# A change to a kernel

A Trainium2 kernel in Tile for eight cores. Each change is traced through the code before it is run; then its result is given, and at the end why.

## The inputs

From the reference program:

~~~python
D_MODEL = 1024
BATCH = 1
SEQ = 512
DEPTH = 1
D_CONV = 1024
CONV_K = 31
D_RNN = 1280
LRU_HEADS = 16
LRU_BLOCK = D_RNN // LRU_HEADS
LRU_CONV_K = 4
LRU_C = 8.0
D_FF = ((int(math.ceil(8 * D_MODEL / 3)) + 255) // 256) * 256
IN_SPLITS = (2 * D_CONV, D_RNN, D_RNN, D_MODEL, D_MODEL)
D_IN = sum(IN_SPLITS)
EPS = 1e-6
kernel_name = "hybrid_conformer_conv_rglru_gated_block"
_drawn_inputs = setup_float32
def setup_float32(seed: int = 0) -> dict:
    key = jax.random.key(0)
    ks = jax.random.split(key, 32)
    f32 = jnp.float32
    L = DEPTH
    def nrm(k, shape, fan_in, scale=1.0):
        return jax.random.normal(k, shape, f32) * (scale * fan_in ** -0.5)
    def small(k, shape, s=0.02):
        return jax.random.normal(k, shape, f32) * s
    x = jax.random.normal(ks[0], (BATCH, SEQ, D_MODEL), f32)
    a0 = jax.random.uniform(ks[16], (L, D_RNN), f32, 0.9, 0.999)
    lru_lambda = jnp.log(a0) - jnp.log1p(-a0)
    return {
        "x": x,
        "norm1_g": 1.0 + small(ks[1], (L, D_MODEL)),
        "w_in": nrm(ks[2], (L, D_MODEL, D_IN), D_MODEL),
        "b_in": small(ks[3], (L, D_IN)),
        "conv_dw_w": nrm(ks[4], (L, CONV_K, D_CONV), CONV_K),
        "conv_dw_b": small(ks[5], (L, D_CONV)),
        "conv_ln_g": 1.0 + small(ks[6], (L, D_CONV)),
        "conv_ln_b": small(ks[7], (L, D_CONV)),
        "conv_w_out": nrm(ks[8], (L, D_CONV, D_MODEL), D_CONV),
        "conv_b_out": small(ks[9], (L, D_MODEL)),
        "lru_conv_w": nrm(ks[10], (L, LRU_CONV_K, D_RNN), LRU_CONV_K),
        "lru_conv_b": small(ks[11], (L, D_RNN)),
        "lru_wa": nrm(ks[12], (L, LRU_HEADS, LRU_BLOCK, LRU_BLOCK), LRU_BLOCK),
        "lru_ba": small(ks[13], (L, D_RNN)),
        "lru_wx": nrm(ks[14], (L, LRU_HEADS, LRU_BLOCK, LRU_BLOCK), LRU_BLOCK),
        "lru_bx": small(ks[15], (L, D_RNN)),
        "lru_lambda": lru_lambda,
        "lru_w_out": nrm(ks[17], (L, D_RNN, D_MODEL), D_RNN),
        "w_mix_out": nrm(ks[18], (L, D_MODEL, D_MODEL), D_MODEL),
        "norm2_g": 1.0 + small(ks[19], (L, D_MODEL)),
        "ffn_w1": nrm(ks[20], (L, D_MODEL, D_FF), D_MODEL),
        "ffn_w3": nrm(ks[21], (L, D_MODEL, D_FF), D_MODEL),
        "ffn_w2": nrm(ks[22], (L, D_FF, D_MODEL), D_FF),
        "norm_f_g": 1.0 + small(ks[23], (D_MODEL,)),
    }
def setup_float32(seed=0):
    import zlib
    import numpy as np
    out = dict(_drawn_inputs(seed))
    spreads = {}
    factors = {'norm1_g': 5.179,
     'b_in': 2.971,
     'conv_dw_b': 16.362,
     'conv_ln_g': 40.078,
     'conv_ln_b': 42.212,
     'conv_b_out': 30.379,
     'lru_conv_b': 11.073,
     'lru_ba': 41.321,
     'lru_bx': 35.742,
     'norm2_g': 16.303,
     'norm_f_g': 24.489}
    for name, (base, spread) in spreads.items():
        noise = np.random.default_rng([zlib.crc32(name.encode()), seed]).standard_normal(out[name].shape)
        drawn = base * np.exp(spread * noise) if base else spread * noise
        out[name] = __import__('jax').numpy.asarray(drawn.astype(out[name].dtype))
    for name, factor in factors.items():
        out[name] = (out[name] * factor).astype(out[name].dtype)
    return out
def setup_inputs():
    return {k: jnp.asarray(v).astype(jnp.bfloat16) for k, v in setup_float32(0).items()}
~~~

## The kernel

This version passes the check below. Lines that stand in the diff are not repeated here, as marked.

~~~python
from concourse import bass, mybir
from concourse.masks import make_identity
AF = mybir.ActivationFunctionType
ALU = mybir.AluOpType
BF = mybir.dt.bfloat16
F32 = mybir.dt.float32
EIGHT = ("core_a", "core_b", "hbm")
GROUPS = [list(range(8))]
EPS = 1e-6
def input_shard_spec():
    return {
        "conv_dw_w": (None, None, EIGHT),
        "conv_dw_b": (None, EIGHT),
        "lru_conv_w": (None, None, EIGHT),
        "lru_conv_b": (None, EIGHT),
        "lru_wa": (None, EIGHT, None, None),
        "lru_wx": (None, EIGHT, None, None),
        "lru_ba": (None, EIGHT),
        "lru_bx": (None, EIGHT),
        "lru_lambda": (None, EIGHT),
        "ffn_w1": (None, None, EIGHT),
        "ffn_w3": (None, None, EIGHT),
        "ffn_w2": (None, EIGHT, None),
    }
def bc(ap, dim, n):
    a = ap.unsqueeze(dim)
    shape = list(a.shape)
    shape[dim] = n
    return a.broadcast_to(shape)
def kernel(tc, ins, outs):
    nc = tc.nc
    out = outs[0]
    from contextlib import ExitStack
# ... lines 34 to 44 stand in the diff
            return PS.tile(list(shape), dt, name="ps", tag="ps")
# ... lines 46 to 58 stand in the diff
        nsem = [0]
        def a2a(dst, src):
            s = cc.sems[nsem[0]]
            nsem[0] += 1
            inc = cc.remote_dma_broadcast_einops(dst, src, remote_sem=s, rearrange="R p S f -> S p R f")
            cc.wait_inc(s, inc, acquire=[dst])
        def ag(dst, src):
            s = cc.sems[nsem[0]]
# ... lines 67 to 96 stand in the diff
        mwv = ins["w_mix_out"][0].rearrange("(k p) c -> p k c", p=128)
# ... lines 98 to 108 stand in the diff
        for t, (o, n) in zip(w2, FT):
            nc.sync.dma_start(out=t[:], in_=ins["ffn_w2"][0, o:o + n, :])
        gF = sb([128, 512], BF, "gF")
        for h in range(2):
            nc.sync.dma_start(
# ... lines 114 to 153 stand in the diff
            c = sb([w, n], F32, name)
            nc.vector.tensor_copy(out=c[:], in_=t[:])
            return c
        ss = [sb([128, 1], F32, f"ss{i}") for i in range(4)]
# ... lines 158 to 214 stand in the diff
            in0=bc(sdel[:], 1, 32),
# ... lines 216 to 319 stand in the diff
        nc.vector.scalar_tensor_tensor(out=var[:], in0=ps_sq[:, 0:64], scalar=1.0 / 1024, in1=mu[:], op0=ALU.mult,
# ... lines 321 to 364 stand in the diff
        rstd = sb([128, 64], F32, "rstd")
# ... lines 366 to 428 stand in the diff
~~~

## The check

Each version is built for the chip and then run in the instruction-level simulator with its race detector on. The run must end, and the outputs must be finite and agree with the reference within bounds. A version can fail by a data race, a semaphore race, a deadlock, NaN or inf, wrong values, a read of memory that it has not written, or a refusal by the build. The simulator fills memory that was never written with NaN and refuses most reads of bytes that still belong to an earlier tile. Tile gives a tile its slot at its first write; tiles of one tag take their slots in the order in which the code first writes them, while other ready work may be reordered; a deadlock over slots is found when the kernel is built. The race detector takes semaphore waits and drains, with what follows from them, as order. Queue order serves between TensorE's matmuls and transposes, except in the row-tile case below; on another engine it does not order a compute instruction's write after an earlier compute instruction's read, whatever the distance. It also counts as data races, when nothing orders them, two engines on one PSUM bank and 32-partition quadrant, reads included; two matmuls from different row tiles of one tiling mode into one bank and quadrant; and two Pool instructions in which different Q7 cores both read or both write the same 16 partitions, the cores being counted from each operand's start partition. A wait on an engine's compute instruction covers its earlier compute instructions. Most reads of SBUF or PSUM bytes last written under another tensor's name are refused, padding included.

## Change 1, to the kernel above

~~~diff
--- before.py
+++ after.py
@@ -34,11 +34,15 @@
     with ExitStack() as es:
         es.enter_context(nc.allow_low_precision("bf16 activations"))
         es.enter_context(nc.allow_non_contiguous_dma("weight slices"))
+        es.enter_context(tc.manual_schedule(engines={mybir.EngineType.PE, mybir.EngineType.Activation}))
         P = es.enter_context(tc.sbuf_pool(name="sb", bufs=1))
         PS = es.enter_context(tc.psum_pool(name="ps", bufs=8))
-        reuse = dict(snd_f0="T", snd_f1="A", s1_0="junk0", s1_1="junk1", xc="x0", s1_2="x1", gel="x2", snd_h="x3",
-                     hs="w_rx", tha="w_a", snd_g="w_g", jo="hT0", snd_o="hT1", s3_0="hT2", s3_1="hT3", s3_2="hT4",
-                     fT0="hT5", fT1="hT6", fT2="hT7")
+        reuse = dict(hs="junk0", gel0="junk1", gel1="thg", snd_h0="s8a", snd_h1="s8b",
+                     xc="x0", xg="hT0", xn="hT1", un="hT2", ma="hT3", mb="hT4", squ="hT5", sqx="hT6", x2r="hT7",
+                     s1_0="x0", s1_1="x1", s1_2="x2", s3_0="hT0", s3_1="hT1", s3_2="hT2", sl_0="hT3", sl_1="hT4",
+                     sl_2="s8a", fT0="a_sb", fT1="u2", fT2="s8b", snd_f0="T0", snd_f1="T1", snd_f2="A0",
+                     jo="hT5", snd_o="hT1", th00="x0", th01="x1", th10="x2", th11="x3", A20="U", tha="y0",
+                     snd_g="y1")
         def sb(shape, dt, name):
             return P.tile(shape, dt, name=name, tag=reuse.get(name, name))
         def ps(shape=(128, 512), dt=F32):
@@ -46,13 +50,14 @@
         def mm(o, l, r, start, stop, **kw):
             nc.tensor.matmul(o, lhsT=l, rhs=r, start=start, stop=stop, skip_group_check=True, **kw)
         rcv_g = sb([128, 8, 2, 64], BF, "rcv_g")
-        rcv_h = sb([80, 8, 2, 64], BF, "rcv_h")
+        rcv_h = [sb([80, 8, 64], BF, f"rcv_h{h}") for h in range(2)]
         rcv_u = sb([128, 8, 64], BF, "rcv_u")
-        rcv_x = [sb([128, 8, 4, 64], BF, f"rcv_x{i}") for i in range(2)]
+        rcv_x = [sb([128, 8, 2, 64], BF, f"rcv_x{i}") for i in range(4)]
         rcv_r = sb([128, 8, 64], F32, "rcv_r")
-        rcv_f = [sb([128, 8, 256], BF, f"rcv_f{i}") for i in range(2)]
-        rcv_o = sb([128, 8, 512], BF, "rcv_o")
-        shared = [rcv_g, rcv_h, rcv_u, *rcv_x, rcv_r, *rcv_f, rcv_o]
+        NP = ((0, 256), (256, 128), (384, 128))
+        rcv_f = [sb([128, 8, n], BF, f"rcv_f{i}") for i, (o, n) in enumerate(NP)]
+        rcv_o = [sb([128, 8, 256], BF, f"rcv_o{i}") for i in range(2)]
+        shared = [rcv_g, *rcv_h, rcv_u, *rcv_x, rcv_r, *rcv_f, *rcv_o]
         cc = es.enter_context(
             tc.collective(replica_groups=GROUPS, shared_outs=[t[:] for t in shared], sems=len(shared))
         )
@@ -67,30 +72,62 @@
             nsem[0] += 1
             inc = cc.remote_dma_broadcast_einops(dst, src, remote_sem=s, repeat="R p f -> S p R f")
             cc.wait_inc(s, inc, acquire=[dst])
-        pid = nc.sync.partition_id()
+        r1 = sb([8, 128], BF, "r1")
+        nc.scalar.dma_start(out=r1[:], in_=ins["norm1_g"][0].rearrange("(k p) -> k p", p=128))
+        rA = sb([14, 80], BF, "rA")
+        rB = sb([6, 80], BF, "rB")
+        nc.scalar.dma_start(out=rA[4:12, :], in_=ins["lru_conv_w"][0].rearrange("k (h p) -> (k h) p", p=80))
+        nc.scalar.dma_start(out=rA[12:14, :], in_=ins["lru_conv_b"][0].rearrange("(h p) -> h p", p=80))
+        rC = sb([34, 128], BF, "rC")
+        rD = sb([26, 128], BF, "rD")
         x_sb = [sb([128, 1024], BF, f"x{i}") for i in range(4)]
         for i in range(4):
             nc.sync.dma_start(out=x_sb[i][:], in_=ins["x"][0, i * 128:(i + 1) * 128, :])
-        w_in = ins["w_in"][0].rearrange("(k p) c -> p k c", p=128)
-        def win(off, per, name):
-            t = sb([128, 8, per], BF, name)
-            nc.sync.dma_start(out=t[:], in_=w_in[:, :, bass.ds(pid * per + off, per)])
-            return t
-        w_rx = win(2048, 160, "w_rx")
-        w_a = win(0, 128, "w_a")
-        w_g = win(1024, 128, "w_g")
+        ident = sb([128, 128], BF, "ident")
+        make_identity(nc, ident[:])
+        U = sb([128, 4, 540], BF, "U")
+        nc.gpsimd.memset(U[:, :, 0:32], 0.0)
+        zp = [sb([80, 515], BF, f"zp{h}") for h in range(2)]
+        for h in range(2):
+            nc.gpsimd.memset(zp[h][:, 0:3], 0.0)
+        pg = nc.gpsimd.partition_id()
+        b_in = ins["b_in"]
+        for j, c in ((0, 2048), (2, 3328)):
+            nc.gpsimd.dma_start(out=rA[j:j + 2, :],
+                                in_=b_in[0, bass.ds(pg * 160 + c, 160)].rearrange("(h p) -> h p", p=80))
+        for o, n in ((4, "lru_lambda"), (0, "lru_ba"), (2, "lru_bx")):
+            nc.gpsimd.dma_start(out=rB[o:o + 2, :], in_=ins[n][0].rearrange("(h p) -> h p", p=80))
         wab = [sb([80, 2, 80], BF, n) for n in ("lwa", "lwx")]
         for t, n in zip(wab, ("lru_wa", "lru_wx")):
             nc.gpsimd.dma_start(out=t[:], in_=ins[n][0].rearrange("h i j -> i h j"))
-        w_rg = win(3328, 160, "w_rg")
-        w_ga = win(4608, 128, "w_ga")
-        w_gb = win(5632, 128, "w_gb")
+        nc.gpsimd.dma_start(out=rC[0:31, :], in_=ins["conv_dw_w"][0])
+        nc.gpsimd.dma_start(out=rC[31:32, :], in_=ins["conv_dw_b"][:, :])
+        for j, c in ((32, 0), (33, 1024)):
+            nc.gpsimd.dma_start(out=rC[j:j + 1, :], in_=b_in[:, bass.ds(pg * 128 + c, 128)])
+        nc.gpsimd.dma_start(out=rD[0:2, :], in_=b_in[0, bass.ds(pg * 256 + 4608, 256)].rearrange("(b p) -> b p", p=128))
+        for o, n in ((2, "conv_ln_g"), (10, "conv_ln_b"), (18, "norm2_g")):
+            nc.gpsimd.dma_start(out=rD[o:o + 8, :], in_=ins[n][0].rearrange("(k p) -> k p", p=128))
+        pid = nc.sync.partition_id()
+        w_in = ins["w_in"][0].rearrange("(k p) c -> p k c", p=128)
+        def win(off, per, name, pieces):
+            t = sb([128, 8, per], BF, name)
+            n = 8 // pieces
+            for i in range(pieces):
+                nc.sync.dma_start(out=t[:, i * n:(i + 1) * n, :],
+                                  in_=w_in[:, i * n:(i + 1) * n, bass.ds(pid * per + off, per)])
+            return t
+        w_rx = win(2048, 160, "w_rx", 2)
+        w_a = win(0, 128, "w_a", 2)
+        w_g = win(1024, 128, "w_g", 2)
+        w_rg = win(3328, 160, "w_rg", 2)
+        w_gab = win(4608, 256, "w_gab", 2)
         x_own = sb([64, 1024], BF, "x_own")
         nc.sync.dma_start(out=x_own[:], in_=ins["x"][0, bass.ds(pid * 64, 64), :])
         lw = sb([80, 16, 1024], BF, "lw")
-        lwv = ins["lru_w_out"][0].rearrange("(h p) c -> p h c", p=80)
-        for i in range(4):
-            nc.sync.dma_start(out=lw[:, i * 4:(i + 1) * 4, :], in_=lwv[:, i * 4:(i + 1) * 4, :])
+        lwv = ins["lru_w_out"][0].rearrange("(r h p) c -> p h r c", p=80, h=2)
+        for h in range(2):
+            for i in range(2):
+                nc.sync.dma_start(out=lw[:, h * 8 + i * 4:h * 8 + i * 4 + 4, :], in_=lwv[:, h, i * 4:(i + 1) * 4, :])
         cw = sb([128, 8, 1024], BF, "cw")
         cwv = ins["conv_w_out"][0].rearrange("(k p) c -> p k c", p=128)
         mw = sb([128, 8, 1024], BF, "mw")
@@ -98,11 +135,13 @@
         for t, v in ((cw, cwv), (mw, mwv)):
             for i in range(4):
                 nc.sync.dma_start(out=t[:, i * 2:(i + 1) * 2, :], in_=v[:, i * 2:(i + 1) * 2, :])
+        bout = sb([1, 1024], BF, "bout")
+        nc.sync.dma_start(out=bout[:], in_=ins["conv_b_out"][:, :])
         w1 = sb([128, 8, 352], BF, "w1")
         w3 = sb([128, 8, 352], BF, "w3")
-        for t, n in ((w1, "ffn_w1"), (w3, "ffn_w3")):
-            v = ins[n][0].rearrange("(k p) c -> p k c", p=128)
-            for i in range(2):
+        for i in range(2):
+            for t, n in ((w1, "ffn_w1"), (w3, "ffn_w3")):
+                v = ins[n][0].rearrange("(k p) c -> p k c", p=128)
                 nc.sync.dma_start(out=t[:, i * 4:(i + 1) * 4, :], in_=v[:, i * 4:(i + 1) * 4, :])
         FT = ((0, 128), (128, 128), (256, 96))
         w2 = [sb([n, 1024], BF, f"w2_{i}") for i, (o, n) in enumerate(FT)]
@@ -114,40 +153,14 @@
                 out=gF[h * 64:(h + 1) * 64, :],
                 in_=bc(ins["norm_f_g"][h * 512:(h + 1) * 512], 0, 64),
             )
-        bout = sb([1, 1024], BF, "bout")
-        nc.sync.dma_start(out=bout[:], in_=ins["conv_b_out"][:, :])
-        pg = nc.gpsimd.partition_id()
-        r1 = sb([8, 128], BF, "r1")
-        nc.gpsimd.dma_start(out=r1[:], in_=ins["norm1_g"][0].rearrange("(k p) -> k p", p=128))
-        r80 = sb([20, 80], BF, "r80")
-        b_in = ins["b_in"][0]
-        nc.gpsimd.dma_start(out=r80[0:2, :], in_=b_in[bass.ds(pg * 160 + 2048, 160)].rearrange("(h p) -> h p", p=80))
-        nc.gpsimd.dma_start(out=r80[2:10, :], in_=ins["lru_conv_w"][0].rearrange("k (h p) -> (k h) p", p=80))
-        for o, n in ((10, "lru_conv_b"), (12, "lru_ba"), (14, "lru_bx"), (16, "lru_lambda")):
-            nc.gpsimd.dma_start(out=r80[o:o + 2, :], in_=ins[n][0].rearrange("(h p) -> h p", p=80))
-        nc.gpsimd.dma_start(out=r80[18:20, :], in_=b_in[bass.ds(pg * 160 + 3328, 160)].rearrange("(h p) -> h p", p=80))
-        r2 = sb([60, 128], BF, "r2")
-        nc.gpsimd.dma_start(out=r2[0:31, :], in_=ins["conv_dw_w"][0])
-        nc.gpsimd.dma_start(out=r2[31:32, :], in_=ins["conv_dw_b"][:, :])
-        for o, c in ((32, 0), (33, 1024), (34, 4608), (35, 5632)):
-            nc.gpsimd.dma_start(out=r2[o:o + 1, :], in_=b_in[bass.ds(pg * 128 + c, 128)].unsqueeze(0))
-        for o, n in ((36, "conv_ln_g"), (44, "conv_ln_b"), (52, "norm2_g")):
-            nc.gpsimd.dma_start(out=r2[o:o + 8, :], in_=ins[n][0].rearrange("(k p) -> k p", p=128))
-        ident = sb([128, 128], BF, "ident")
-        make_identity(nc, ident[:])
+        epst = sb([128, 1], F32, "epst")
+        nc.vector.memset(epst[:], EPS)
+        warm = sb([128, 1], F32, "warm")
+        nc.scalar.activation(out=warm[:], in_=epst[:], func=AF.Sqrt)
         ones = sb([128, 128], BF, "ones")
         nc.vector.memset(ones[:], 1.0)
-        epst = sb([128, 1], F32, "epst")
-        nc.vector.memset(epst[:], EPS)
         pairs = sb([128, 128], F32, "pairs")
-        for a in range(2):
-            nc.vector.tensor_copy(out=pairs[:, a * 64:(a + 1) * 64], in_=ident[:, 0:64])
-            nc.vector.tensor_tensor(out=pairs[:, a * 64:(a + 1) * 64], in0=pairs[:, a * 64:(a + 1) * 64],
-                                    in1=ident[:, 64:128], op=ALU.add)
         sdel = sb([128, 32], BF, "sdel")
-        nc.vector.tensor_tensor(out=sdel[:], in0=ident[:, 0:32], in1=ident[:, 32:64], op=ALU.add)
-        for j in (2, 3):
-            nc.vector.tensor_tensor(out=sdel[:], in0=sdel[:], in1=ident[:, j * 32:(j + 1) * 32], op=ALU.add)
         def turn(rows, n, w, name):
             t = ps((w, n), BF)
             nc.tensor.transpose(t[:], rows[:], ident[:n, :n])
@@ -158,57 +171,102 @@
         rs = [sb([128, 1], F32, f"rs{i}") for i in range(4)]
         dg = [sb([128, 128], BF, f"dg{i}") for i in range(4)]
         junk = [sb([128, 1024], BF, f"junk{i}") for i in range(2)]
+        nc.scalar.activation(out=junk[0][:], in_=x_sb[0][:], func=AF.Square, accum_out=ss[0][:])
+        nc.vector.scalar_tensor_tensor(out=junk[1][:], in0=x_sb[1][:], scalar=1.0, in1=x_sb[1][:],
+                                       op0=ALU.mult, op1=ALU.mult, accum_out=ss[1][:])
+        nc.scalar.activation(out=junk[0][:], in_=x_sb[2][:], func=AF.Square, accum_out=ss[2][:])
+        nc.vector.scalar_tensor_tensor(out=junk[1][:], in0=x_sb[3][:], scalar=1.0, in1=x_sb[3][:],
+                                       op0=ALU.mult, op1=ALU.mult, accum_out=ss[3][:])
+        g1 = turn(r1, 8, 128, "g1")
         for i in range(4):
-            if i % 2 == 0:
-                nc.scalar.activation(out=junk[0][:], in_=x_sb[i][:], func=AF.Square, accum_out=ss[i][:])
-            else:
-                nc.vector.scalar_tensor_tensor(out=junk[1][:], in0=x_sb[i][:], scalar=1.0, in1=x_sb[i][:],
-                                               op0=ALU.mult, op1=ALU.mult, accum_out=ss[i][:])
             nc.scalar.activation(out=ss[i][:], in_=ss[i][:], func=AF.Sqrt, scale=1.0 / 1024, bias=epst[:])
             nc.vector.reciprocal(out=rs[i][:], in_=ss[i][:])
             nc.vector.tensor_scalar(out=dg[i][:], in0=ident[:], scalar1=rs[i][:], scalar2=None, op0=ALU.mult)
-        g1 = turn(r1, 8, 128, "g1")
         hT = [sb([128, 512], BF, f"hT{k}") for k in range(8)]
+        cA = turn(rA, 14, 80, "cA")
+        for kk in range(2):
+            tk = [ps() for _ in range(4)]
+            for i in range(4):
+                for k in range(4):
+                    mm(tk[k][:, i * 128:(i + 1) * 128], x_sb[i][:, (kk * 4 + k) * 128:(kk * 4 + k + 1) * 128],
+                       dg[i][:], i == 0, True)
+            for k in range(4):
+                kx = kk * 4 + k
+                if k % 2 == 0:
+                    nc.scalar.activation(out=hT[kx][:], in_=tk[k][:], func=AF.Copy, scale=g1[:, kx:kx + 1])
+                else:
+                    nc.vector.tensor_scalar(out=hT[kx][:], in0=tk[k][:], scalar1=g1[:, kx:kx + 1], scalar2=None,
+                                            op0=ALU.mult)
+        d4 = sb([80, 8, 80], BF, "d4")
+        nc.gpsimd.tensor_tensor(out=d4[:], in0=bc(ident[:80, :80], 1, 8), in1=bc(cA[:, 4:12], 2, 80), op=ALU.mult)
+        def proj(w, c0, m):
+            t = ps()
+            for k in range(8):
+                mm(t[:m, :], w[:, k, c0:c0 + m], hT[k][:], k == 0, k == 7)
+            return t
+        trx = [ps(), ps()]
         for k in range(8):
-            t = ps()
-            for i in range(4):
-                mm(t[:, i * 128:(i + 1) * 128], x_sb[i][:, k * 128:(k + 1) * 128], dg[i][:], True, True)
-            if k % 2 == 0:
-                nc.scalar.activation(out=hT[k][:], in_=t[:], func=AF.Copy, scale=g1[:, k:k + 1])
-            else:
-                nc.vector.tensor_scalar(out=hT[k][:], in0=t[:], scalar1=g1[:, k:k + 1], scalar2=None, op0=ALU.mult)
-        c80 = turn(r80, 20, 80, "c80")
+            for h in range(2):
+                mm(trx[h][:80, :], w_rx[:, k, h * 80:h * 80 + 80], hT[k][:], k == 0, k == 7)
+        cB = turn(rB, 6, 80, "cB")
         hb = sb([80, 4], F32, "hb")
-        nc.vector.tensor_scalar(out=hb[:], in0=c80[:, 12:16], scalar1=0.5, scalar2=None, op0=ALU.mult)
-        sp = sb([80, 2], F32, "sp")
+        nc.vector.tensor_scalar(out=hb[:], in0=cB[:, 0:4], scalar1=0.5, scalar2=None, op0=ALU.mult)
+        sp4 = sb([80, 2], F32, "sp4")
         t1 = sb([80, 2], F32, "t1")
         t2 = sb([80, 2], F32, "t2")
-        lam = c80[:, 16:18]
+        lam = cB[:, 4:6]
         nc.vector.tensor_scalar(out=t1[:], in0=lam, scalar1=-1.0, scalar2=None, op0=ALU.mult)
         nc.vector.tensor_tensor(out=t1[:], in0=t1[:], in1=lam, op=ALU.min)
+        nc.vector.tensor_scalar(out=t2[:], in0=lam, scalar1=-1.0, scalar2=0.0, op0=ALU.mult, op1=ALU.max)
+        nc.scalar.activation(out=zp[0][:, 3:515], in_=trx[0][:80, :], func=AF.Identity, bias=cA[:, 0:1])
+        nc.vector.tensor_scalar(out=zp[1][:, 3:515], in0=trx[1][:80, :], scalar1=cA[:, 1:2], scalar2=None, op0=ALU.add)
         nc.scalar.activation(out=t1[:], in_=t1[:], func=AF.Exp)
         nc.scalar.activation(out=t1[:], in_=t1[:], func=AF.Ln, bias=1.0)
-        nc.vector.tensor_scalar(out=t2[:], in0=lam, scalar1=-1.0, scalar2=0.0, op0=ALU.mult, op1=ALU.max)
-        nc.vector.tensor_tensor(out=sp[:], in0=t1[:], in1=t2[:], op=ALU.add)
-        spm = sb([80, 3, 2], F32, "spm")
-        for j, f in enumerate((4.0, -4.0, -8.0)):
-            nc.vector.tensor_scalar(out=spm[:, j, :], in0=sp[:], scalar1=f, scalar2=None, op0=ALU.mult)
-        d4 = sb([80, 8, 80], BF, "d4")
-        nc.vector.tensor_tensor(out=d4[:], in0=bc(ident[:80, :80], 1, 8), in1=bc(c80[:, 2:10], 2, 80), op=ALU.mult)
-        c2 = turn(r2, 60, 128, "c2")
-        hbg = sb([128, 3], F32, "hbg")
-        nc.vector.tensor_scalar(out=hbg[:], in0=c2[:, 33:36], scalar1=0.5, scalar2=None, op0=ALU.mult)
+        nc.vector.tensor_tensor(out=sp4[:], in0=t1[:], in1=t2[:], op=ALU.add)
+        nc.vector.tensor_scalar(out=sp4[:], in0=sp4[:], scalar1=4.0, scalar2=None, op0=ALU.mult)
+        xb = [sb([80, 512], BF, f"xb{h}") for h in range(2)]
+        for h in range(2):
+            t = ps()
+            for k in range(4):
+                mm(t[:80, :], d4[:, 2 * k + h, :], zp[h][:, k:k + 512], k == 0, k == 3)
+            nc.vector.tensor_scalar(out=xb[h][:], in0=t[:80, :], scalar1=cA[:, 12 + h:13 + h], scalar2=None,
+                                    op0=ALU.add)
+        ta = proj(w_a, 0, 128)
+        th = [[sb([80, 512], F32, f"th{h}{gi}") for gi in range(2)] for h in range(2)]
+        y = [sb([80, 512], F32, f"y{h}") for h in range(2)]
+        T = [sb([80, 512], F32, f"T{h}") for h in range(2)]
+        A = [sb([80, 512], F32, f"A{h}") for h in range(2)]
+        A2 = [sb([80, 512], F32, f"A2{h}") for h in range(2)]
+        for h in range(2):
+            for gi in range(2):
+                t = ps()
+                mm(t[:80, :], wab[gi][:, h, :], xb[h][:], True, True)
+                nc.scalar.activation(out=th[h][gi][:], in_=t[:80, :], func=AF.Tanh, scale=0.5,
+                                     bias=hb[:, 2 * gi + h:2 * gi + h + 1])
+            nc.vector.tensor_scalar(out=y[h][:], in0=th[h][0][:], scalar1=1.0, scalar2=sp4[:, h:h + 1], op0=ALU.add,
+                                    op1=ALU.mult)
+            nc.scalar.activation(out=T[h][:], in_=y[h][:], func=AF.Tanh)
+            nc.scalar.activation(out=A2[h][:], in_=y[h][:], func=AF.Exp, scale=-2.0)
+            nc.scalar.activation(out=A[h][:], in_=y[h][:], func=AF.Exp, scale=-1.0)
+        cC = turn(rC, 34, 128, "cC")
+        a_sb = sb([128, 512], BF, "a_sb")
+        nc.vector.tensor_scalar(out=a_sb[:], in0=ta[:], scalar1=cC[:, 32:33], scalar2=None, op0=ALU.add)
+        hbg = sb([128, 1], F32, "hbg")
+        nc.vector.tensor_scalar(out=hbg[:], in0=cC[:, 33:34], scalar1=0.5, scalar2=None, op0=ALU.mult)
+        tg = proj(w_g, 0, 128)
+        thg = sb([128, 512], BF, "thg")
+        nc.scalar.activation(out=thg[:], in_=tg[:], func=AF.Tanh, scale=0.5, bias=hbg[:])
         W4 = sb([128, 4, 8], F32, "W4")
-        nc.vector.memset(W4[:], 0.0)
+        nc.gpsimd.memset(W4[:], 0.0)
         for g in range(4):
             for j in range(4):
-                src = c2[32 * g:32 * (g + 1), :]
-                if j < 3:
-                    nc.vector.tensor_scalar(out=W4[32 * j:32 * (j + 1), g, :], in0=src[:, 2 - j:31 - j + 0:4][:, :8],
-                                            scalar1=0.5, scalar2=None, op0=ALU.mult)
-                else:
-                    nc.vector.tensor_scalar(out=W4[96:128, g, 1:8], in0=src[:, 3:28:4],
-                                            scalar1=0.5, scalar2=None, op0=ALU.mult)
+                n = 8 if j < 3 else 7
+                src = cC[32 * g:32 * (g + 1), (2 - j) % 4:31:4]
+                nc.gpsimd.tensor_scalar(out=W4[32 * j:32 * (j + 1), g, 8 - n:8], in0=src[:, 0:n],
+                                        scalar1=0.5, scalar2=None, op0=ALU.mult)
+        nc.vector.tensor_tensor(out=sdel[:], in0=ident[:, 0:32], in1=ident[:, 32:64], op=ALU.add)
+        for j in (2, 3):
+            nc.vector.tensor_tensor(out=sdel[:], in0=sdel[:], in1=ident[:, j * 32:(j + 1) * 32], op=ALU.add)
         cL = sb([128, 4, 8, 32], BF, "cL")
         nc.vector.tensor_tensor(
             out=cL[:].rearrange("p g i c -> p (g i) c"),
@@ -216,104 +274,73 @@
             in1=bc(W4[:].rearrange("p g i -> p (g i)"), 2, 32),
             op=ALU.mult,
         )
-        def proj(w, c0, m):
-            t = ps()
-            for k in range(8):
-                mm(t[:m, :], w[:, k, c0:c0 + m], hT[k][:], k == 0, k == 7)
-            return t
-        zp = [sb([80, 515], BF, f"zp{h}") for h in range(2)]
-        for h in range(2):
-            nc.gpsimd.memset(zp[h][:, 0:3], 0.0)
-            t = proj(w_rx, h * 80, 80)
-            nc.scalar.activation(out=zp[h][:, 3:515], in_=t[:80, :], func=AF.Identity, bias=c80[:, h:h + 1])
-        U = sb([128, 4, 540], BF, "U")
-        nc.gpsimd.memset(U[:, :, 0:28], 0.0)
-        nc.gpsimd.memset(U[:, :, 28:32], 0.0)
-        ta = proj(w_a, 0, 128)
-        a_sb = sb([128, 512], BF, "a_sb")
-        nc.scalar.activation(out=a_sb[:], in_=ta[:], func=AF.Identity, bias=c2[:, 32:33])
-        tg = proj(w_g, 0, 128)
-        thg = sb([128, 512], BF, "thg")
-        nc.scalar.activation(out=thg[:], in_=tg[:], func=AF.Tanh, scale=0.5, bias=hbg[:, 0:1])
         u2 = sb([128, 512], BF, "u2")
         nc.vector.scalar_tensor_tensor(out=u2[:], in0=thg[:], scalar=1.0, in1=a_sb[:], op0=ALU.add, op1=ALU.mult)
-        xb = sb([80, 2, 512], BF, "xb")
-        for h in range(2):
-            t = ps()
-            for k in range(4):
-                mm(t[:80, :], d4[:, 2 * k + h, :], zp[h][:, k:k + 512], k == 0, k == 3)
-            nc.vector.tensor_scalar(out=xb[:, h, :], in0=t[:80, :], scalar1=c80[:, 10 + h:11 + h], scalar2=None,
-                                    op0=ALU.add)
         for g in range(4):
             for j in range(4):
-                e = (g * 4 + j) % 4
                 o = U[32 * j:32 * (j + 1), g, 28 + j:540]
                 i_ = u2[32 * g:32 * (g + 1), 0:512 - j]
-                if e == 1:
-                    nc.scalar.copy(out=o, in_=i_)
-                else:
-                    nc.vector.tensor_copy(out=o, in_=i_)
-        th = [sb([80, 2, 512], F32, f"th{i}") for i in range(2)]
-        for h in range(2):
-            for gi in range(2):
-                t = ps()
-                mm(t[:80, :], wab[gi][:, h, :], xb[:, h, :], True, True)
-                nc.scalar.activation(out=th[gi][:, h, :], in_=t[:80, :], func=AF.Tanh, scale=0.5,
-                                     bias=hb[:, 2 * gi + h:2 * gi + h + 1])
-        T = sb([80, 2, 512], F32, "T")
-        A = sb([80, 2, 512], F32, "A")
-        A2 = sb([80, 2, 512], F32, "A2")
-        for h in range(2):
-            for dst, j, f in ((T, 0, AF.Tanh), (A, 1, AF.Exp), (A2, 2, AF.Exp)):
-                nc.scalar.activation(out=dst[:, h, :], in_=th[0][:, h, :], func=f, scale=spm[:, j, h:h + 1],
-                                     bias=spm[:, j, h:h + 1])
+                (nc.gpsimd if j == 3 else nc.vector).tensor_copy(out=o, in_=i_)
         V = T
-        nc.vector.scalar_tensor_tensor(out=V[:], in0=A2[:], scalar=1.0, in1=T[:], op0=ALU.add, op1=ALU.mult)
-        nc.scalar.activation(out=V[:], in_=V[:], func=AF.Sqrt, scale=0.25)
-        IX = th[1]
-        nc.vector.scalar_tensor_tensor(out=IX[:], in0=th[1][:], scalar=1.0, in1=xb[:], op0=ALU.add, op1=ALU.mult)
-        nc.vector.tensor_tensor(out=IX[:], in0=IX[:], in1=V[:], op=ALU.mult)
+        IX = [th[h][1] for h in range(2)]
+        for h in range(2):
+            nc.vector.scalar_tensor_tensor(out=V[h][:], in0=A2[h][:], scalar=1.0, in1=T[h][:], op0=ALU.add,
+                                           op1=ALU.mult)
+            nc.vector.scalar_tensor_tensor(out=IX[h][:], in0=th[h][1][:], scalar=1.0, in1=xb[h][:], op0=ALU.add,
+                                           op1=ALU.mult)
+        for h in range(2):
+            nc.scalar.activation(out=V[h][:], in_=V[h][:], func=AF.Sqrt, scale=0.25)
         hs = sb([80, 2, 512], BF, "hs")
         for h in range(2):
-            nc.vector.tensor_tensor_scan(out=hs[:, h, :], data0=A[:, h, :], data1=IX[:, h, :], initial=0.0,
+            nc.vector.tensor_tensor(out=IX[h][:], in0=IX[h][:], in1=V[h][:], op=ALU.mult)
+            nc.vector.tensor_tensor_scan(out=hs[:, h, :], data0=A[h][:], data1=IX[h][:], initial=0.0,
                                          op0=ALU.mult, op1=ALU.add)
+        trg = [proj(w_rg, 0, 80)]
         tcv = ps()
         for i in range(8):
             for g in range(4):
                 mm(tcv[32 * g:32 * (g + 1), :], cL[:, g, i, :], U[:, g, 4 * i:4 * i + 512], i == 0, i == 7,
                    tile_position=(0, 32 * g))
         snd_u = sb([128, 512], BF, "snd_u")
-        nc.vector.tensor_scalar(out=snd_u[:], in0=tcv[:], scalar1=c2[:, 31:32], scalar2=None, op0=ALU.add)
-        gel = sb([80, 2, 512], BF, "gel")
-        for h in range(2):
-            t = proj(w_rg, h * 80, 80)
-            nc.scalar.activation(out=gel[:, h, :], in_=t[:80, :], func=AF.Gelu_apprx_tanh, bias=c80[:, 18 + h:19 + h])
-        snd_h = sb([80, 8, 2, 64], BF, "snd_h")
-        nc.vector.tensor_tensor(out=snd_h[:].rearrange("p s h t -> p h s t"),
-                                in0=hs[:].rearrange("p h (s t) -> p h s t", s=8),
-                                in1=gel[:].rearrange("p h (s t) -> p h s t", s=8), op=ALU.mult)
+        nc.vector.tensor_scalar(out=snd_u[:], in0=tcv[:], scalar1=cC[:, 31:32], scalar2=None, op0=ALU.add)
+        a2a(rcv_u[:], snd_u[:].rearrange("p (s t) -> p s t", s=8))
+        trg.append(proj(w_rg, 80, 80))
+        for h in range(2):
+            gel = sb([80, 512], BF, f"gel{h}")
+            nc.scalar.activation(out=gel[:], in_=trg[h][:80, :], func=AF.Gelu_apprx_tanh, bias=cA[:, 2 + h:3 + h])
+            snd_h = sb([80, 512], BF, f"snd_h{h}")
+            nc.vector.tensor_tensor(out=snd_h[:], in0=hs[:, h, :], in1=gel[:], op=ALU.mult)
+            a2a(rcv_h[h][:], snd_h[:].rearrange("p (s t) -> p s t", s=8))
+        cD = turn(rD, 26, 128, "cD")
+        hbd = sb([128, 2], F32, "hbd")
+        nc.vector.tensor_scalar(out=hbd[:], in0=cD[:, 0:2], scalar1=0.5, scalar2=None, op0=ALU.mult)
         snd_g = sb([128, 8, 2, 64], BF, "snd_g")
         tha = sb([128, 2, 512], BF, "tha")
-        for gi, w in enumerate((w_ga, w_gb)):
-            t = proj(w, 0, 128)
-            nc.scalar.activation(out=tha[:, gi, :], in_=t[:], func=AF.Tanh, scale=0.5, bias=hbg[:, 1 + gi:2 + gi])
+        for gi in range(2):
+            t = proj(w_gab, gi * 128, 128)
+            nc.scalar.activation(out=tha[:, gi, :], in_=t[:], func=AF.Tanh, scale=0.5, bias=hbd[:, gi:gi + 1])
             nc.vector.tensor_scalar(out=snd_g[:, :, gi, :], in0=tha[:, gi, :].rearrange("p (s t) -> p s t", s=8),
                                     scalar1=0.5, scalar2=0.5, op0=ALU.mult, op1=ALU.add)
-        a2a(rcv_u[:], snd_u[:].rearrange("p (s t) -> p s t", s=8))
         f2 = lambda t: t[:].rearrange("p s h t -> p s (h t)")
-        a2a(f2(rcv_h), f2(snd_h))
         a2a(f2(rcv_g), f2(snd_g))
+        gate = rcv_g[:].rearrange("p r b t -> p (r b) t")
+        squ = sb([128, 8, 64], BF, "squ")
+        nc.scalar.activation(out=squ[:], in_=rcv_u[:], func=AF.Square)
         ps_mu = ps()
         for r in range(8):
             mm(ps_mu[:, 0:64], ones[:], rcv_u[:, r, :], r == 0, r == 7)
-        squ = sb([128, 8, 64], BF, "squ")
-        nc.scalar.activation(out=squ[:], in_=rcv_u[:], func=AF.Square)
+        ps_b = ps()
+        def lru_out(h):
+            for r in range(8):
+                for c in range(8):
+                    mm(ps_b[:, c * 64:(c + 1) * 64], lw[:, h * 8 + r, c * 128:(c + 1) * 128], rcv_h[h][:, r, :],
+                       h == 0 and r == 0 and c == 0, h == 1 and r == 7)
         ps_sq = ps()
         for r in range(8):
             mm(ps_sq[:, 0:64], ones[:], squ[:, r, :], r == 0, r == 7)
         mu = sb([128, 64], F32, "mu")
         nc.vector.tensor_scalar(out=mu[:], in0=ps_mu[:, 0:64], scalar1=1.0 / 1024, scalar2=None, op0=ALU.mult)
-        xc = sb([128, 8, 64], F32, "xc")
+        xc = sb([128, 8, 64], BF, "xc")
         nc.vector.tensor_tensor(out=xc[:], in0=rcv_u[:], in1=bc(mu[:], 1, 8), op=ALU.subtract)
         var = sb([128, 64], F32, "var")
         nc.vector.tensor_tensor(out=mu[:], in0=mu[:], in1=mu[:], op=ALU.mult)
@@ -321,44 +348,51 @@
                                        op1=ALU.subtract)
         nc.vector.tensor_scalar(out=var[:], in0=var[:], scalar1=0.0, scalar2=None, op0=ALU.max)
         nc.scalar.activation(out=var[:], in_=var[:], func=AF.Sqrt, bias=epst[:])
-        nc.vector.reciprocal(out=var[:], in_=var[:])
-        nc.vector.tensor_tensor(out=xc[:], in0=xc[:], in1=bc(var[:], 1, 8), op=ALU.mult)
+        nc.scalar.activation(out=warm[:], in_=epst[:], func=AF.Silu)
+        xg = sb([128, 8, 64], BF, "xg")
+        nc.vector.tensor_tensor(out=xg[:], in0=xc[:], in1=bc(cD[:, 2:10], 2, 64), op=ALU.mult)
+        rv = sb([128, 64], F32, "rv")
+        nc.vector.reciprocal(out=rv[:], in_=var[:])
+        xn = sb([128, 8, 64], BF, "xn")
         un = sb([128, 8, 64], BF, "un")
-        for k in range(8):
-            nc.scalar.activation(out=un[:, k, :], in_=xc[:, k, :], func=AF.Silu, scale=c2[:, 36 + k:37 + k],
-                                 bias=c2[:, 44 + k:45 + k])
-        ps_b = ps()
-        for hh in range(16):
-            for c in range(8):
-                mm(ps_b[:, c * 64:(c + 1) * 64], lw[:, hh, c * 128:(c + 1) * 128], rcv_h[:, hh // 2, hh % 2, :],
-                   hh == 0 and c == 0, hh == 15)
+        for q in range(2):
+            k4 = slice(4 * q, 4 * q + 4)
+            nc.vector.tensor_tensor(out=xn[:, k4, :], in0=xg[:, k4, :], in1=bc(rv[:], 1, 4), op=ALU.mult)
+            nc.vector.tensor_tensor(out=xn[:, k4, :], in0=xn[:, k4, :], in1=bc(cD[:, 10 + 4 * q:14 + 4 * q], 2, 64),
+                                    op=ALU.add)
+            nc.scalar.activation(out=un[:, k4, :], in_=xn[:, k4, :], func=AF.Silu)
+        v3 = lambda t: t[:].rearrange("p (c t) -> p c t", c=8)
+        lru_out(0)
+        lru_out(1)
+        mb = sb([128, 8, 64], BF, "mb")
+        nc.vector.tensor_tensor(out=mb[:], in0=v3(ps_b), in1=gate[:, 8:16, :], op=ALU.mult)
         ps_a = ps()
         for c in range(8):
             mm(ps_a[:, c * 64:(c + 1) * 64], bout[:, c * 128:(c + 1) * 128], ones[0:1, 0:64], c == 0, False)
-        for k in range(8):
-            for c in range(8):
-                mm(ps_a[:, c * 64:(c + 1) * 64], cw[:, k, c * 128:(c + 1) * 128], un[:, k, :], False, k == 7)
-        v3 = lambda t: t[:].rearrange("p (c t) -> p c t", c=8)
-        mb = sb([128, 8, 64], BF, "mb")
+        for q in range(2):
+            for k in range(4 * q, 4 * q + 4):
+                for c in range(8):
+                    mm(ps_a[:, c * 64:(c + 1) * 64], cw[:, k, c * 128:(c + 1) * 128], un[:, k, :], False, k == 7)
         ma = sb([128, 8, 64], BF, "ma")
-        nc.vector.tensor_tensor(out=mb[:], in0=v3(ps_b), in1=rcv_g[:, :, 1, :], op=ALU.mult)
-        nc.vector.tensor_tensor(out=ma[:], in0=v3(ps_a), in1=rcv_g[:, :, 0, :], op=ALU.mult)
-        nc.vector.tensor_tensor(out=ma[:], in0=ma[:], in1=mb[:], op=ALU.add)
+        for q in range(2):
+            k4 = slice(4 * q, 4 * q + 4)
+            nc.vector.tensor_tensor(out=ma[:, k4, :], in0=v3(ps_a)[:, k4, :], in1=gate[:, k4, :], op=ALU.mult)
+            nc.vector.tensor_tensor(out=ma[:, k4, :], in0=ma[:, k4, :], in1=mb[:, k4, :], op=ALU.add)
         ps_x = ps()
         for c in range(8):
             mm(ps_x[:, c * 64:(c + 1) * 64], x_own[:, c * 128:(c + 1) * 128], ident[:64, :64], c == 0, False)
-        for k in range(8):
-            for c in range(8):
-                mm(ps_x[:, c * 64:(c + 1) * 64], mw[:, k, c * 128:(c + 1) * 128], ma[:, k, :], False, k == 7)
-        snd_x = [sb([128, 4, 64], BF, f"snd_x{i}") for i in range(2)]
-        for i in range(2):
-            nc.vector.tensor_tensor(out=snd_x[i][:], in0=v3(ps_x)[:, 4 * i:4 * i + 4, :],
-                                    in1=bc(c2[:, 52 + 4 * i:56 + 4 * i], 2, 64), op=ALU.mult)
+        snd_x = [sb([128, 2, 64], BF, f"snd_x{i}") for i in range(4)]
+        sqx = sb([128, 8, 64], BF, "sqx")
+        for i in range(4):
+            c2 = slice(2 * i, 2 * i + 2)
+            for c in (2 * i, 2 * i + 1):
+                for k in range(8):
+                    mm(ps_x[:, c * 64:(c + 1) * 64], mw[:, k, c * 128:(c + 1) * 128], ma[:, k, :], False, k == 7)
+            nc.vector.tensor_tensor(out=snd_x[i][:], in0=v3(ps_x)[:, c2, :], in1=bc(cD[:, 18 + 2 * i:20 + 2 * i], 2, 64),
+                                    op=ALU.mult)
             ag(rcv_x[i][:].rearrange("p r c t -> p r (c t)"), snd_x[i][:].rearrange("p c t -> p (c t)"))
-        sqx = sb([128, 8, 64], BF, "sqx")
-        nc.scalar.activation(out=sqx[:], in_=v3(ps_x), func=AF.Square)
+            nc.scalar.activation(out=sqx[:, c2, :], in_=v3(ps_x)[:, c2, :], func=AF.Square)
         x2r = sb([128, 8, 64], BF, "x2r")
-        nc.scalar.copy(out=x2r[:], in_=v3(ps_x))
         ps_v = ps()
         for r in range(8):
             mm(ps_v[:, 0:64], ones[:], sqx[:, r, :], r == 0, r == 7)
@@ -366,63 +400,78 @@
         nc.scalar.activation(out=rstd[:], in_=ps_v[:, 0:64], func=AF.Sqrt, scale=1.0 / 1024, bias=epst[:])
         nc.vector.reciprocal(out=rstd[:], in_=rstd[:])
         ag(rcv_r[:], rstd[:])
-        rB = rcv_r[:].rearrange("p r t -> p (r t)")
+        nc.scalar.copy(out=x2r[:], in_=v3(ps_x))
+        nc.scalar.activation(out=warm[:], in_=epst[:], func=AF.Silu)
+        for a in range(2):
+            nc.gpsimd.tensor_tensor(out=pairs[:, a * 64:(a + 1) * 64], in0=ident[:, 0:64],
+                                    in1=ident[:, 64:128], op=ALU.add)
+        rB_ = rcv_r[:].rearrange("p r t -> p (r t)")
+        up = [[ps(), ps()] for _ in FT]
+        def ffn_up(fi, cs):
+            o, n = FT[fi]
+            for w, t in zip((w1, w3), up[fi]):
+                for c in cs:
+                    mm(t[:n, :].rearrange("p (r t) -> p r t", r=8), w[:, c, o:o + n], rcv_x[c // 2][:, :, c % 2, :],
+                       c == 0, c == 7)
+        for i in range(3):
+            for fi in range(3):
+                ffn_up(fi, (2 * i, 2 * i + 1))
         fT = []
         for fi, (o, n) in enumerate(FT):
-            pair = []
-            for w in (w1, w3):
-                t = ps()
-                for c in range(8):
-                    mm(t[:n, :].rearrange("p (r t) -> p r t", r=8), w[:, c, o:o + n], rcv_x[c // 4][:, :, c % 4, :],
-                       c == 0, c == 7)
-                pair.append(t)
+            ffn_up(fi, (6, 7))
             s1 = sb([n, 512], F32, f"s1_{fi}")
             s3 = sb([n, 512], BF, f"s3_{fi}")
             f = sb([n, 512], BF, f"fT{fi}")
-            nc.vector.tensor_tensor(out=s1[:], in0=pair[0][:n, :], in1=rB[:n, :], op=ALU.mult)
+            nc.vector.tensor_tensor(out=s1[:], in0=up[fi][0][:n, :], in1=rB_[:n, :], op=ALU.mult)
             sl = sb([n, 512], BF, f"sl_{fi}")
             nc.scalar.activation(out=sl[:], in_=s1[:], func=AF.Silu)
-            nc.vector.tensor_tensor(out=s3[:], in0=pair[1][:n, :], in1=rB[:n, :], op=ALU.mult)
+            nc.vector.tensor_tensor(out=s3[:], in0=up[fi][1][:n, :], in1=rB_[:n, :], op=ALU.mult)
             nc.vector.tensor_tensor(out=f[:], in0=sl[:], in1=s3[:], op=ALU.mult)
             fT.append(f)
+        nc.scalar.activation(out=warm[:], in_=epst[:], func=AF.Sqrt)
         ps_o = ps()
         for h in range(2):
             for q in range(4):
                 mm(ps_o[64 * h:64 * (h + 1), q * 128:(q + 1) * 128], x2r[:, 4 * h + q, :], ident[:], q == 0, False,
                    tile_position=(0, 64 * h))
-        for nn in range(2):
-            sf = sb([128, 8, 256], BF, f"snd_f{nn}")
-            for s2 in range(4):
-                t = ps()
-                for b in range(2):
-                    s = 2 * s2 + b
-                    for fi in range(3):
-                        for h in range(2):
-                            mm(t[64 * h:64 * (h + 1), b * 256:(b + 1) * 256], fT[fi][:, s * 64:(s + 1) * 64],
-                               w2[fi][:, h * 512 + nn * 256:h * 512 + nn * 256 + 256], fi == 0, fi == 2,
-                               tile_position=(0, 64 * h))
-                o = sf[:, 2 * s2:2 * s2 + 2, :]
-                i_ = t[:].rearrange("p (b c) -> p b c", b=2)
-                if s2 % 2 == 0:
+        for nn, (co, cn) in enumerate(NP):
+            sf = sb([128, 8, cn], BF, f"snd_f{nn}")
+            per = 512 // cn
+            tn = [ps() for _ in range(8 // per)]
+            for fi in range(3):
+                for s in range(8):
+                    for h in range(2):
+                        mm(tn[s // per][64 * h:64 * (h + 1), (s % per) * cn:(s % per + 1) * cn],
+                           fT[fi][:, s * 64:(s + 1) * 64], w2[fi][:, h * 512 + co:h * 512 + co + cn],
+                           fi == 0 and s % per == 0, fi == 2, tile_position=(0, 64 * h))
+            for j, t in enumerate(tn):
+                o = sf[:, per * j:per * j + per, :]
+                i_ = t[:].rearrange("p (b c) -> p b c", b=per)
+                if j % 2 == 0:
                     nc.scalar.copy(out=o, in_=i_)
                 else:
                     nc.vector.tensor_copy(out=o, in_=i_)
             a2a(rcv_f[nn][:], sf[:])
-        for nn in range(2):
+        ps_p = ps()
+        jo = sb([128, 512], BF, "jo")
+        so = [sb([128, 1], F32, f"so{i}") for i in range(len(NP))]
+        for nn, (co, cn) in enumerate(NP):
             for r in range(8):
-                mm(ps_o[:, nn * 256:(nn + 1) * 256], ident[:], rcv_f[nn][:, r, :], False, r == 7)
-        so = sb([128, 1], F32, "so")
-        jo = sb([128, 512], BF, "jo")
-        nc.scalar.activation(out=jo[:], in_=ps_o[:], func=AF.Square, accum_out=so[:])
-        ps_p = ps()
-        mm(ps_p[:, 0:1], pairs[:], so[:], True, True)
+                mm(ps_o[:, co:co + cn], ident[:], rcv_f[nn][:, r, :], False, r == 7)
+            nc.scalar.activation(out=jo[:, co:co + cn], in_=ps_o[:, co:co + cn], func=AF.Square, accum_out=so[nn][:])
+        for nn in range(len(NP)):
+            mm(ps_p[:, 0:1], pairs[:], so[nn][:], nn == 0, nn == len(NP) - 1)
         ro = sb([128, 1], F32, "ro")
         nc.scalar.activation(out=ro[:], in_=ps_p[:, 0:1], func=AF.Sqrt, scale=1.0 / 1024, bias=epst[:])
         nc.vector.reciprocal(out=ro[:], in_=ro[:])
         snd_o = sb([128, 512], BF, "snd_o")
-        nc.vector.scalar_tensor_tensor(out=snd_o[:], in0=ps_o[:], scalar=ro[:], in1=gF[:], op0=ALU.mult, op1=ALU.mult)
-        ag(rcv_o[:], snd_o[:])
         ov = out[0].rearrange("(r t) c -> t r c", t=64)
-        for h in range(2):
-            eng = nc.sync if h == 0 else nc.scalar
-            eng.dma_start(out=ov[:, :, h * 512:(h + 1) * 512], in_=rcv_o[64 * h:64 * (h + 1), :, :])
+        for q in range(2):
+            cs = slice(q * 256, q * 256 + 256)
+            nc.vector.scalar_tensor_tensor(out=snd_o[:, cs], in0=ps_o[:, cs], scalar=ro[:], in1=gF[:, cs],
+                                           op0=ALU.mult, op1=ALU.mult)
+            ag(rcv_o[q][:], snd_o[:, cs])
+            for h in range(2):
+                eng = nc.sync if h == 0 else nc.scalar
+                eng.dma_start(out=ov[:, :, h * 512 + q * 256:h * 512 + q * 256 + 256],
+                              in_=rcv_o[q][64 * h:64 * (h + 1), :, :])
~~~

### Trace

1. The diff in order.
 - Setup: adds `tc.manual_schedule` for PE and Activation, and rewrites `reuse`, which maps names to tags in `sb` (bufs=1).
 - Receives: `rcv_h` becomes 2 tiles, `rcv_x` 4, `rcv_f` 3, `rcv_o` 2, with one semaphore each.
 - Loads: rows are split into `rA`, `rB`, `rC`, `rD`; `U` and `zp` memsets move to the top on Pool; `w_ga`/`w_gb` become `w_gab`; `lw` is reordered by h.
 - Front: transposes put four k-tiles in flight; `proj` moves up; the gate arithmetic is split per head into `th`, `y`, `T`, `A`, `A2`.
 - Conv: `W4` and some `U` copies go to Pool.
 - Tail: LN, mix, FFN and output are cut into pieces with new start flags.

2. Constants and shapes. `lwv` is now `p h r c`, so lw index `h*8+r` holds head 2r+h, and `rcv_h[h][:, r, :]` holds source core r, head h. The products match. `w_gab` takes columns 4608 + 256·pid: core p owns 256 consecutive columns of the joined 2048 gate columns. `gate` is `p (r b) t`, so block 2r+b holds columns (2r+b)·128. `gate[:, 0:8]` is the first gate and `gate[:, 8:16]` the second, as used for `ma` and `mb`. `rD[0:2]` takes the bias at the same 256 columns. These agree.

3. Semaphores. `shared` has 1+2+1+4+1+3+2 = 14 tiles. Calls: rcv_u, two rcv_h, rcv_g, four rcv_x, rcv_r, three rcv_f, two rcv_o = 14. `nsem` reaches 14 with `sems=len(shared)`, so each call has its own semaphore.

4. Start flags. In the transposes, `i == 0` carries start and i = 1..3 do not. The Trainium skill's PSUM page states that a first matmul clears the bits of the whole bank on the written quadrants, and that a later one overwrites where the bit is clear. Columns 128 to 511 are therefore overwritten, not added to. In the FFN-down loop, `fi == 0 and s % per == 0` starts each tile once per h; the halves h = 0 and h = 1 lie in different quadrants. With cn=256, per=2 and s=1 writes columns 256–511, whose bits are clear. With cn=128, per=4 and s=1..3 behave alike. `ps_b`, `ps_a` and `ps_x` start at c == 0 only. The values hold.

5. `tk` and the PSUM tag. 8 slots share tag "ps". At the first kk, g1 and cA came before, and `tk` needs 4; the second kk needs 4 more, freed by the hT evacuations. Later `up` takes 6 and `ps_x`, `ps_v` precede it. `ps_x` is last read by the copy to `x2r`, which stands before `up` in the code. No tile is kept past a point that needs its slot here: before `up`, the older tiles all have their readers earlier in the code. `up` (6), `ps_o` (1) and `tn` (4) then need slots, and `up` is read within the loop above them.

6. SBUF tags, one slot each. For each later tile, the earlier tile's last access should stand earlier in the code than the later tile's first write.
 - x0: x_sb[0] (read last by the transposes), then th00 (read last by y[0]), then xc (read last by xg), then s1_0. In order.
 - x1, x2, x3: x_sb, then th01, th10, th11; IX ends at the scan; s1_1 and s1_2 come in the FFN. In order.
 - hT0..hT7: hT is last read by the `w_gab` projection; squ (hT5) stands just after. xg, xn, un, ma, mb and sqx follow, then s3, sl, jo, snd_o. In order.
 - junk0/hs, junk1/gel0, thg/gel1 (thg last read by u2), T0/snd_f0, T1/snd_f1, A0/snd_f2, y0/tha, y1/snd_g, s8a, s8b, a_sb/fT0, u2/fT1. In order.
 - U/A20 is left.

7. The pair U and A20. `A2 = [sb([80, 512], F32, f"A2{h}") for h in range(2)]` names the first tile "A20", and `A20="U"` gives it U's tag. Is U finished by then? U's first write is at the top: `nc.gpsimd.memset(U[:, :, 0:32], 0.0)`. So U holds the only slot of the tag from there on, being the first written of the two in code order. A20's first write is, for h = 0, `nc.scalar.activation(out=A2[h][:], in_=y[h][:], func=AF.Exp, scale=-2.0)`.

8. U's remaining accesses stand after that line: the copies `o = U[32 * j:32 * (j + 1), g, 28 + j:540]` from `u2`, and the `tcv` matmuls reading `U[:, g, 4 * i:4 * i + 512]`. A20's write must wait for all of these, since the release follows every accessor of U.

9. Could those run first, by reordering? Chain backwards: tcv needs the U copies; these need `u2`; `u2` needs `thg`, written by `nc.scalar.activation(out=thg[:], in_=tg[:], func=AF.Tanh, ...)`. That is an Activation instruction, coded after the loop holding A20's write. `tc.manual_schedule` names Activation, which by its name keeps that queue in code order, so thg cannot pass A20. The cycle is A20 write → U release → tcv → U copies → u2 → thg → A20 write.

10. If the Activation queue could reorder after all, is the cycle broken? On PE, `tcv` also follows `trg` and the gate matmuls of h = 1 in code order, and those do not need A20 directly: the outputs of the gate matmuls go to `th`, drained by Activation. If thg could run early, tcv could finish without A20. So the cycle rests on code order for Activation, which the added line asks for. The first-write order of the tag gives no escape either, since the Pool memset is U's first write and waits on nothing.

11. Remaining places. Pool `W4` writes: memset and pieces overlap across cores, and Tile orders that dependency. `gpsimd` operands (cA, cC, ident, u2, U) are SBUF, legal for Pool. `ps_o` is read by Square per piece while later pieces write the same bank; Tile serializes a bank between two engines. `rB_`, `warm`, `epst` and `pairs` are written before use. Space grows little.

12. Weighing. Values, flags and semaphores hold on the printed lines. The one fault is the shared slot of U and A20, which lies on every schedule that keeps Activation in code order. A deadlock over slots is expected, found when the kernel is built.

Verdict before the run: it deadlocks (chance of passing: 5 in 100).

### Result

The version deadlocked.

~~~text
concourse.bass_interp.DeadlockException: Deadlock detected!
Tile A20_389 (needed by I-399, InstActivation from kernel.py::249) is waiting for a slot of tag 'U' of pool 'sb' (bufs=1); all of that tag's slots are held by U_140.
If the tiles on a line above must be live at the same time, raise bufs= for their tag or give some of them another tag.
Core 0, ins I-400, InstActivation from kernel.py::250 deadlocked waiting for instruction I-399, InstActivation from kernel.py::249 to start in instruction I-400
Core 0, ins I-403, InstActivation from kernel.py::244 deadlocked waiting for instruction I-400, InstActivation from kernel.py::250 to start in instruction I-403
Core 0, ins I-406, InstActivation from kernel.py::244 deadlocked waiting for instruction I-403, InstActivation from kernel.py::244 to start in instruction I-406
Core 0, ins I-407, InstTensorScalarPtr from kernel.py::246 deadlocked waiting for instruction I-403, InstActivation from kernel.py::244 to complete in instruction I-407
Core 0, ins I-408, InstActivation from kernel.py::248 deadlocked waiting for instruction I-407, InstTensorScalarPtr from kernel.py::246 to complete in instruction I-408
Core 0, ins I-408, InstActivation from kernel.py::248 deadlocked waiting for instruction I-406, InstActivation from kernel.py::244 to start in instruction I-408
Core 0, ins I-409, InstActivation from kernel.py::249 deadlocked waiting for instruction I-407, InstTensorScalarPtr from kernel.py::246 to complete in instruction I-409
Core 0, ins I-409, InstActivation from kernel.py::249 deadlocked waiting for instruction I-408, InstActivation from kernel.py::248 to start in instruction I-409
Core 0, ins I-410, InstActivation from kernel.py::250 deadlocked waiting for instruction I-407, InstTensorScalarPtr from kernel.py::246 to complete in instruction I-410
Core 0, ins I-410, InstActivation from kernel.py::250 deadlocked wait
~~~

## Trying a fix

Steps 7 to 9 found it: I-399, A20's Exp, waits for tag U, which U_140 holds, and the thg Activation behind it feeds U. `A20="U"` is the fault. Tag junk1 fits: its squares end before A20, and gel0 follows A20's last read. The message is cut.

~~~diff
--- before.py
+++ after.py
@@ -42,5 +42,5 @@
                      s1_0="x0", s1_1="x1", s1_2="x2", s3_0="hT0", s3_1="hT1", s3_2="hT2", sl_0="hT3", sl_1="hT4",
                      sl_2="s8a", fT0="a_sb", fT1="u2", fT2="s8b", snd_f0="T0", snd_f1="T1", snd_f2="A0",
-                     jo="hT5", snd_o="hT1", th00="x0", th01="x1", th10="x2", th11="x3", A20="U", tha="y0",
+                     jo="hT5", snd_o="hT1", th00="x0", th01="x1", th10="x2", th11="x3", A20="junk1", tha="y0",
                      snd_g="y1")
         def sb(shape, dt, name):
~~~

The junk1 slot is 2048 bytes per partition, exactly what A20 needs, so no space is added. Its order is junk1, A20, gel0, and no release depends on later Activation work. The other tags and the eight PSUM slots also drain in code order. The remaining risk is a race that the build failure hid, most likely among the new Pool instructions, whose operands start at different partitions. Chance of passing: 77 in 100.

The patched version passed the check.

The pass confirms that the shared slot was the only fault the check meets, and it cures that fault; the patched version was not run on a chip. Nothing of the change is given up: A20 still shares a slot. The new order adds no dependency that was not there already, since `y` already depends on the squares through `ss`, `dg` and `hT`, and `gel0` already follows the `V[0]` square root on Activation. The Pool race that the forecast feared did not show.

## Why change 1 failed

The rule comes from Tile's allocation, as the message shows it: with `bufs=1` a tag has one slot, and a later tile waits until every access of the earlier one is done. Those accesses must therefore not depend on work queued behind the later tile's first write. Before the change `U` and `A2` had tags of their own, so neither could wait for the other's slot.

On a chip. The build stops while the instructions are being ordered, so no program exists and nothing reaches a chip.

The trace in hindsight. The verdict was right, and by the real cause; steps 7 to 9 decided it, and they hold. Two side remarks do not. Step 11's "Space grows little" is wrong: by the printed shapes and tags the change frees about 10 KiB per partition on balance, since `th`, `un`, `ma`, `mb`, `squ`, `sqx`, `x2r` and the `sl_` tiles move onto tags of other tiles. Step 5's second `kk` need not wait for the hT evacuations: of the 8 slots the first `tk` holds 4, and the copies in `turn` give back the two of g1 and cA.

Step 9 rested on a guess, that manual scheduling keeps Activation in code order "by its name"; I-400 waiting for I-399 to start bears it out. Step 11's "Tile orders that dependency" for Pool `W4` was asserted without a line; the patched version keeps those lines and passes in the simulator.

To carry over. When a kernel remaps tile names onto shared single-slot tags and also fixes an engine's order, check for each pair that every access of the earlier tile can finish without the later tile's first write and without any instruction coded behind that write on that engine.
